# A change to a kernel

A Trainium2 kernel in Tile for eight cores. Each change is traced through the code before it is run; then its result is given, and at the end why.

## The reference

~~~python
import math
import jax, jax.numpy as jnp
from jax import lax
import numpy as np
D_MODEL = 1024
BATCH = 1
SEQ = 512
DEPTH = 2
N_MIXERS = 2
N_CONV = (DEPTH + 1) // 2
N_ATTN = DEPTH // 2
CONV_WIDTH = 31
N_HEADS = 16
HEAD_DIM = D_MODEL // N_HEADS
BLOCK_Q = 128
PEER_HEADS = 8
PEER_DQ = 256
PEER_DQH = PEER_DQ // 2
N_KEYS = 128
N_EXPERTS = N_KEYS * N_KEYS
PEER_TOPK = 16
PEER_CHUNK = 128
ADA_CHUNKS = 6
EPS = 1e-6
kernel_name = 'hybrid_conv_stickbreak_peer_adaln'
def _rmsnorm(x, g):
    x32 = x.astype(jnp.float32)
    y = x32 * lax.rsqrt(jnp.mean(x32 * x32, axis=-1, keepdims=True) + EPS)
    return y.astype(x.dtype) * g
def _layernorm(x, g, b):
    x32 = x.astype(jnp.float32)
    mu = jnp.mean(x32, axis=-1, keepdims=True)
    var = jnp.mean(jnp.square(x32 - mu), axis=-1, keepdims=True)
    y = (x32 - mu) * lax.rsqrt(var + EPS)
    return y.astype(x.dtype) * g + b
def _conformer_conv(h, w_in, b_in, w_dw, b_dw, ln_g, ln_b, w_out, b_out):
    a, gate = jnp.split(h @ w_in + b_in, 2, axis=-1)
    u = a * jax.nn.sigmoid(gate)
    u = lax.conv_general_dilated(
        u, w_dw[:, None, :], window_strides=(1,),
        padding=[(CONV_WIDTH - 1, 0)],
        dimension_numbers=('NWC', 'WIO', 'NWC'),
        feature_group_count=D_MODEL) + b_dw
    u = jax.nn.silu(_layernorm(u, ln_g, ln_b))
    return u @ w_out + b_out
def _stick_breaking_attention(h, w_qkv, w_o):
    B, S, _ = h.shape
    qkv = (h @ w_qkv).reshape(B, S, 3, N_HEADS, HEAD_DIM)
    q = jnp.transpose(qkv[:, :, 0], (0, 2, 1, 3))
    k = jnp.transpose(qkv[:, :, 1], (0, 2, 1, 3))
    v = jnp.transpose(qkv[:, :, 2], (0, 2, 1, 3))
    scale = 1.0 / math.sqrt(HEAD_DIM)
    outs = []
    for blk in range(S // BLOCK_Q):
        q0 = blk * BLOCK_Q
        kend = q0 + BLOCK_Q
        qb = q[:, :, q0:kend]
        kb = k[:, :, :kend]
        vb = v[:, :, :kend]
        z = jnp.einsum('bhqd,bhkd->bhqk', qb, kb).astype(jnp.float32) * scale
        t_idx = q0 + jnp.arange(BLOCK_Q)[:, None]
        s_idx = jnp.arange(kend)[None, :]
        mask = s_idx < t_idx
        log_beta = jax.nn.log_sigmoid(z)
        log_1m = jnp.where(mask, -jax.nn.softplus(z), 0.0)
        log_w = log_beta + lax.cumsum(log_1m, axis=3, reverse=True) - log_1m
        a = jnp.where(mask, jnp.exp(log_w), 0.0).astype(vb.dtype)
        outs.append(jnp.einsum('bhqk,bhkd->bhqd', a, vb))
    o = jnp.concatenate(outs, axis=2)
    o = jnp.transpose(o, (0, 2, 1, 3)).reshape(B, S, N_HEADS * HEAD_DIM)
    return o @ w_o
def _peer(h, w_q, sub_keys, u_tab, v_tab):
    B, S, D = h.shape
    T = B * S
    hf = h.reshape(T, D)
    q = (hf @ w_q).reshape(T, PEER_HEADS, 2, PEER_DQH)
    s = jnp.einsum('thcd,hcnd->thcn', q, sub_keys).astype(jnp.float32)
    top_s, top_i = lax.top_k(s, PEER_TOPK)
    cand = (top_s[:, :, 0, :, None] + top_s[:, :, 1, None, :]).reshape(
        T, PEER_HEADS, PEER_TOPK * PEER_TOPK)
    best_s, best_c = lax.top_k(cand, PEER_TOPK)
    i1 = jnp.take_along_axis(top_i[:, :, 0], best_c // PEER_TOPK, axis=-1)
    i2 = jnp.take_along_axis(top_i[:, :, 1], best_c % PEER_TOPK, axis=-1)
    experts = i1 * N_KEYS + i2
    gates = jax.nn.softmax(best_s, axis=-1).astype(h.dtype)
    n_chunk = T // PEER_CHUNK
    hk = PEER_HEADS * PEER_TOPK
    xs = hf.reshape(n_chunk, PEER_CHUNK, D)
    es = experts.reshape(n_chunk, PEER_CHUNK, hk)
    gs = gates.reshape(n_chunk, PEER_CHUNK, hk)
    def chunk(args):
        xc, ec, gc = args
        u_sel = u_tab[ec]
        act = jax.nn.gelu(jnp.einsum('tkd,td->tk', u_sel, xc), approximate=False) * gc
        return jnp.einsum('tk,tkd->td', act, v_tab[ec])
    y = lax.map(chunk, (xs, es, gs))
    return y.reshape(B, S, D)
def setup_float32(seed: int = 0) -> dict:
    key = jax.random.key(0)
    ks = jax.random.split(key, 24)
    D = D_MODEL
    n = jax.random.normal
    f = jnp.float32
    inv = D ** -0.5
    return {
        'x': n(ks[0], (BATCH, SEQ, D), f),
        'c': n(ks[1], (BATCH, D), f),
        'ada_w': n(ks[2], (DEPTH, D, ADA_CHUNKS * D), f) * (0.5 * inv),
        'ada_b': n(ks[3], (DEPTH, ADA_CHUNKS * D), f) * 0.01,
        'norm_mix_g': 1.0 + 0.02 * n(ks[4], (DEPTH, D), f),
        'norm_ffn_g': 1.0 + 0.02 * n(ks[5], (DEPTH, D), f),
        'cv_w_in': n(ks[6], (N_CONV, D, 2 * D), f) * inv,
        'cv_b_in': n(ks[7], (N_CONV, 2 * D), f) * 0.01,
        'cv_w_dw': n(ks[8], (N_CONV, CONV_WIDTH, D), f) * CONV_WIDTH ** -0.5,
        'cv_b_dw': n(ks[9], (N_CONV, D), f) * 0.01,
        'cv_ln_g': 1.0 + 0.02 * n(ks[10], (N_CONV, D), f),
        'cv_ln_b': n(ks[11], (N_CONV, D), f) * 0.01,
        'cv_w_out': n(ks[12], (N_CONV, D, D), f) * inv,
        'cv_b_out': n(ks[13], (N_CONV, D), f) * 0.01,
        'sb_w_qkv': n(ks[14], (N_ATTN, D, 3 * N_HEADS * HEAD_DIM), f) * inv,
        'sb_w_o': n(ks[15], (N_ATTN, N_HEADS * HEAD_DIM, D), f) * (N_HEADS * HEAD_DIM) ** -0.5,
        'pk_w_q': n(ks[16], (DEPTH, D, PEER_HEADS * PEER_DQ), f) * inv,
        'pk_keys': n(ks[17], (DEPTH, PEER_HEADS, 2, N_KEYS, PEER_DQH), f) * PEER_DQH ** -0.5,
        'pk_u': n(ks[18], (DEPTH, N_EXPERTS, D), f) * inv,
        'pk_v': n(ks[19], (DEPTH, N_EXPERTS, D), f),
        'final_g': 1.0 + 0.02 * n(ks[20], (D,), f),
    }
def reference_float32(x, c, ada_w, ada_b, norm_mix_g, norm_ffn_g, cv_w_in, cv_b_in, cv_w_dw,
              cv_b_dw, cv_ln_g, cv_ln_b, cv_w_out, cv_b_out, sb_w_qkv, sb_w_o,
              pk_w_q, pk_keys, pk_u, pk_v, final_g):
    c_act = jax.nn.silu(c)
    for i in range(DEPTH):
        mod = (c_act @ ada_w[i] + ada_b[i])[:, None, :]
        sh1, sc1, g1, sh2, sc2, g2 = jnp.split(mod, ADA_CHUNKS, axis=-1)
        h = _rmsnorm(x, norm_mix_g[i]) * (1.0 + sc1) + sh1
        j = i // N_MIXERS
        if i % N_MIXERS == 0:
            m = _conformer_conv(h, cv_w_in[j], cv_b_in[j], cv_w_dw[j], cv_b_dw[j],
                                cv_ln_g[j], cv_ln_b[j], cv_w_out[j], cv_b_out[j])
        else:
            m = _stick_breaking_attention(h, sb_w_qkv[j], sb_w_o[j])
        x = x + g1 * m
        h = _rmsnorm(x, norm_ffn_g[i]) * (1.0 + sc2) + sh2
        x = x + g2 * _peer(h, pk_w_q[i], pk_keys[i], pk_u[i], pk_v[i])
    return _rmsnorm(x, final_g)
_drawn_inputs = setup_float32
def setup_float32(seed=0):
    import zlib
    import numpy as np
    out = dict(_drawn_inputs(seed))
    spreads = {}
    factors = {'norm_mix_g': 2.736,
     'cv_b_in': 4.221,
     'cv_b_dw': 3.205,
     'cv_ln_g': 2.922,
     'cv_ln_b': 4.126,
     'cv_b_out': 3.014,
     'final_g': 2.939}
    for name, (base, spread) in spreads.items():
        noise = np.random.default_rng([zlib.crc32(name.encode()), seed]).standard_normal(out[name].shape)
        drawn = base * np.exp(spread * noise) if base else spread * noise
        out[name] = __import__('jax').numpy.asarray(drawn.astype(out[name].dtype))
    for name, factor in factors.items():
        out[name] = (out[name] * factor).astype(out[name].dtype)
    return out
def setup_inputs():
    return {k: jnp.asarray(v).astype(jnp.bfloat16) for k, v in setup_float32(0).items()}
def reference(**inputs):
    out = reference_float32(**{k: v.astype(jnp.float32) for k, v in inputs.items()})
    return jax.tree.map(lambda v: v.astype(jnp.bfloat16), out)
~~~

## The kernel

This version passes the check below. Parts that the changes do not touch are left out, as marked.

~~~python
from concourse import mybir
import concourse.bass as bass
BF = mybir.dt.bfloat16
F16 = mybir.dt.float16
F32 = mybir.dt.float32
I32 = mybir.dt.int32
ALU = mybir.AluOpType
ACTF = mybir.ActivationFunctionType
AX = mybir.AxisListType
ET = mybir.EngineType
S8 = ("core_a", "core_b", "hbm")
GROUPS = [list(range(8))]
EPS = 1e-6
NEG = -3.0e38
SYNC = mybir.DependencyInfo(mybir.DependencyClass.Sync, mybir.DependencyReason.DATA)
def input_shard_spec():
    return {
        "c": (None, S8),
        "ada_w": (None, S8, None),
        "cv_w_dw": (None, None, S8),
        "cv_b_dw": (None, S8),
        "pk_w_q": (None, None, S8),
        "pk_keys": (None, S8, None, None, None),
        "pk_u": (None, S8, None),
        "pk_v": (None, S8, None),
    }
def kernel(tc, ins, outs):
    nc = tc.nc
    out = outs[0]
    V, A, P, T, SP = nc.vector, nc.scalar, nc.gpsimd, nc.tensor, nc.sync
# ... lines 31 to 35 left out
    ):
        def psum(dt=F32, n=None):
            return pp.tile([128, n or (512 if dt == F32 else 1024)], dt, name="ps", tag="ps")
        def exchange(dst, src, **kw):
            with tc.collective(replica_groups=GROUPS, shared_outs=[dst], sems=1) as cc:
                inc = cc.remote_dma_broadcast_einops(dst, src, remote_sem=cc.sems[0], **kw)
                cc.wait_inc(cc.sems[0], inc, acquire=[dst], expected_ns=2500)
        def reduce_exchange(dst, src, pattern):
            with tc.collective(replica_groups=GROUPS, shared_ins=[src], shared_outs=[dst], sems=1) as cc:
                inc = cc.remote_dma_broadcast_einops(dst, src, remote_sem=cc.sems[0], reduce=pattern, op=ALU.add)
                cc.wait_inc(cc.sems[0], inc, acquire=[dst], acquire_for_writing=[src], expected_ns=2500)
        def bc(ap, shape, axis):
            return ap.unsqueeze(axis).to_broadcast(shape)
        flight = []
        def load(out_, in_, depth=2):
            i = SP.dma_start(out=out_, in_=in_)
            if len(flight) >= depth:
                tc.add_manual_dep(i.ins, flight[-depth].ins.name, SYNC, reason="bound the loads in flight")
            flight.append(i)
            return i
        vgm = big.tile([16, 128], BF, name="vgm", offset=65536)
        vgf = big.tile([16, 128], BF, name="vgf", offset=65792)
        vr = cp.tile([34, 128], BF, name="vr")
        vw = cp.tile([32, 128], BF, name="vw")
        cT = cp.tile([128, 1], BF, name="cT")
        def rows(ap):
            return ap.rearrange("(r q) -> r q", q=128)
        A.dma_start(out=cT[:], in_=ins["c"][0, :].rearrange("(p o) -> p o", o=1))
        csig = cp.tile([128, 1], F32, name="csig")
        adab = cp.tile([96, 128], BF, name="adab")
# ... lines 66 to 74 left out
        ada = [big.tile([128, 6144], BF, name=f"ada{l}", offset=81920 + 12288 * l) for l in range(2)]
        def load_ada(l, *parts):
            for i in parts:
                load(ada[l][:, 1024 * i:1024 * i + 1024], ins["ada_w"][l, :, 1024 * i:1024 * i + 1024], depth=3)
        xt = [cp.tile([128, 2, 1024], BF, name=f"xt{h}", tag="ob", bufs=2) for h in range(2)]
        win = big.tile([128, 8, 256], BF, name="win", offset=24576)
        winm = big.tile([128, 8, 256], F16, name="winm", offset=61440)
        xs = [big.tile([32, 1024], BF, name=f"xs{h}", offset=28672 + 2048 * h) for h in range(2)]
        def load_x(h):
            for i in range(2):
                load(xt[h][:, i, :], ins["x"][0, 256 * h + 128 * i:256 * h + 128 * i + 128, :], depth=3)
        load_ada(0, 0, 1)
        load_x(0)
        for g in (1, 0):
            for k in (0, 4):
                load(win[:, k:k + 4, 128 * g:128 * g + 128], ins["cv_w_in"][0, 128 * k:128 * k + 512, bass.ds(pid * 128 + 1024 * g, 128)].rearrange("(k p) f -> p k f", p=128), depth=3)
            if g == 1:
                SP.dma_start(out=vr[32:34, :], in_=ins["cv_b_in"][0].rearrange("(g q) -> g q", q=1024)[:, bass.ds(pid * 128, 128)])
                for (r0, v) in ((0, ins["cv_ln_g"][0, :]), (8, ins["cv_ln_b"][0, :]), (16, ins["cv_b_out"][0, :]), (24, ins["final_g"][:])):
                    SP.dma_start(out=vr[r0:r0 + 8, :], in_=rows(v))
        P.memset(winm[:, 0, 0:1], 0.0)
        load_x(1)
        load_ada(0, 2, 3, 4, 5)
        wo, wq, kn, nat, vt, UT = {}, {}, {}, {}, {}, {}
        RA, RB = 0, 32768
        def load_wo(m, src):
            wo[m] = big.tile([128, 8, 1024], BF, name=f"wo{m}", offset=65536)
            for k in range(8):
                load(wo[m][:, k, :], src[128 * k:128 * k + 128, :], depth=2 if m else 3)
        def load_routing(l):
            wq[l] = cp.tile([128, 8, 256], BF, name="wq")
            for k in (0, 4):
                load(wq[l][:, k:k + 4, :], ins["pk_w_q"][l, 128 * k:128 * k + 512, :].rearrange("(k p) f -> p k f", p=128), depth=2 if l else 3)
            kn[l] = cp.tile([128, 2, 128], BF, name="kn")
            SP.dma_start(out=kn[l][:], in_=ins["pk_keys"][l, 0].rearrange("c n d -> n c d"))
        def load_u(l, *tiles):
            for a in tiles:
                nat[l, a] = big.tile([128, 1024], BF, name=f"nat{l}{a}", offset=(RA if l else RB) + 2048 * a)
                load(nat[l, a][:], ins["pk_u"][l, 128 * a:128 * a + 128, :], depth=2 if l else 3)
        def load_v(l):
            for a in range(16):
                vt[l, a] = big.tile([128, 1024], BF, name=f"vt{l}{a}", offset=(RA if l else RB) + 2048 * a)
                load(vt[l, a][:], ins["pk_v"][l, 128 * a:128 * a + 128, :])
# ... lines 118 to 125 left out
        onesf = cp.tile([128, 128], F32, name="onesf")
        P.memset(onesf[:], 1.0)
        id16 = cp.tile([128, 128], F16, name="id16")
        P.affine_select(out=id16[:], in_=onesf[:], pattern=[[-1, 128]], compare_op=ALU.is_equal, fill=0.0, base=0, channel_multiplier=1)
        idb = cp.tile([128, 128], BF, name="idb")
        V.tensor_copy(idb[:], id16[:])
        mean16 = cp.tile([128, 128], F16, name="mean16")
        V.memset(mean16[:], 1.0 / 1024.0)
        meanb = cp.tile([128, 128], BF, name="meanb")
        V.memset(meanb[:], 1.0 / 1024.0)
        epsc = cp.tile([128, 1], F32, name="epsc")
        P.memset(epsc[:], -0.5)
        u = cp.tile([128, 544], F16, name="u")
        V.memset(u[:, 0:32], 0.0)
        ca = cp.tile([128, 1], F16, name="ca")
        va = cp.tile([128, 128], F32, name="va")
        vc = cp.tile([128, 34], F32, name="vc")
        vwc = cp.tile([128, 32], F32, name="vwc")
        gmix = [va[:, 8 * l:8 * l + 8] for l in range(2)]
        gffn = [va[:, 16 + 8 * l:24 + 8 * l] for l in range(2)]
        lng, lnb, bout, fing = vc[:, 0:8], vc[:, 8:16], vc[:, 16:24], vc[:, 24:32]
        bin0, bin1, wdw, bdw = vc[:, 32:33], vc[:, 33:34], vwc[:, 0:31], vwc[:, 31:32]
        SH = [128, 8, 32]
        def flat(ap):
            return ap.rearrange("p a b -> p (a b)")
        def rsqrt(y, v, n):
            t = cp.tile([128, n], F32, name=f"nt{n}", tag=f"nt{n}", bufs=2)
            w = cp.tile([128, n], F32, name=f"nw{n}", tag=f"nw{n}", bufs=2)
            V.tensor_scalar(out=y.bitcast(I32), in0=v.bitcast(I32), scalar1=-0.5, scalar2=1597463007.0, op0=ALU.mult, op1=ALU.add)
            V.tensor_tensor(out=t[:], in0=y, in1=y, op=ALU.mult)
            V.tensor_scalar(out=y, in0=y, scalar1=0.37480021, scalar2=None, op0=ALU.mult)
            V.tensor_tensor(out=t[:], in0=t[:], in1=v, op=ALU.mult)
            V.scalar_tensor_tensor(out=w[:], in0=t[:], scalar=-3.337006270686025, in1=t[:], op0=ALU.add, op1=ALU.mult)
            V.scalar_tensor_tensor(out=y, in0=w[:], scalar=5.005098142192727, in1=y, op0=ALU.add, op1=ALU.mult)
        M = [None, None]
        msums = {}
        def mod_sums(l, j0, j1, i0=None, i1=None):
            i0, i1 = (j0, j1) if i0 is None else (i0, i1)
            pm = psum()
            if (l, j0) not in msums:
                msums[l, j0] = cp.tile([128, 8 * (j1 - j0)], F32, name=f"ms{l}{j0}")
            for b in range(8 * i0, 8 * i1):
                T.matmul(pm[:, b:b + 1], ada[l][:, 128 * b:128 * b + 128], ca[:], start=b == 8 * i0, stop=True, skip_group_check=True)
            (V.tensor_copy if j0 else A.copy)(msums[l, j0][:, 8 * (i0 - j0):8 * (i1 - j0)], pm[:, 8 * i0:8 * i1])
        def mod_send(l, j0, j1):
            mg = cp.tile([128, 8, 8 * (j1 - j0)], F32, name=f"mg{l}{j0}", tag="mg")
            exchange(mg[:], msums[l, j0][:], repeat="R p j -> S p R j")
            msums[l, j0] = mg
        def mod_use(l, j0, j1):
            mg = msums[l, j0]
            if j0 == 0:
                M[l] = cp.tile([128, 6, 8], F32, name=f"m{l}")
            m = M[l][:, j0:j1, :]
            V.tensor_reduce(out=flat(m), in_=mg[:].rearrange("p r j -> p j r"), axis=AX.X, op=ALU.add)
            V.tensor_tensor(out=flat(m), in0=flat(m), in1=va[:, 32 + 48 * l + 8 * j0:32 + 48 * l + 8 * j1], op=ALU.add)
            for (j, g) in ((1, gmix[l]), (4, gffn[l])):
                if j0 <= j < j1:
                    V.scalar_tensor_tensor(out=M[l][:, j, :], in0=M[l][:, j, :], scalar=1.0, in1=g, op0=ALU.add, op1=ALU.mult)
        def mod(l, name):
            return M[l][:, ("b1", "a1", "g1", "b2", "a2", "g2").index(name), :]
        kT = {}
        def transpose_keys(l):
            kT[l] = cp.tile([128, 2, 128], BF, name="kT")
            ps = psum(BF)
            for c in range(2):
                T.transpose(ps[:, 128 * c:128 * c + 128], kn[l][:, c, :], idb[:])
            V.tensor_copy(flat(kT[l][:]), ps[:, 0:256])
        def transpose_u(l, *tiles):
            for a in tiles:
                UT[l, a] = big.tile([128, 1024], BF, name=f"UT{l}{a}", offset=(RB if l else RA) + 2048 * a)
                ps = psum(BF)
                for c in range(8):
                    T.transpose(ps[:, 128 * c:128 * c + 128], nat[l, a][:, 128 * c:128 * c + 128], idb[:])
                eng = V.tensor_copy if a in ((0, 11, 13, 15) if l else (4, 6, 8)) else A.copy
                eng(UT[l, a][:], ps[:])
        def rstd_of(h, sqb, eng=None):
            pv = psum()
            for k in range(8):
                T.matmul(pv[:, 0:32], meanb[:], sqb[:, k, :], start=k == 0, stop=k == 7)
            ve = cp.tile([128, 32], F32, name=f"ve{h}")
            V.tensor_scalar(out=ve[:], in0=pv[:, 0:32], scalar1=EPS, scalar2=None, op0=ALU.add)
            rs = cp.tile([128, 32], F32, name=f"rs{h}")
            if eng is P:
                P.tensor_tensor(out=rs[:], in0=ve[:], in1=epsc[:].to_broadcast([128, 32]), op=ALU.pow)
            else:
                rsqrt(rs[:], ve[:], 32)
            return rs
        xres = [cp.tile(SH, F32, name=f"xres{h}") for h in range(2)]
        sqx = [cp.tile(SH, BF, name=f"sqx{h}") for h in range(2)]
        xa = [cp.tile(SH, F32, name=f"xa{h}") for h in range(2)]
        hall = [None, None]
        def residual(h, pz, g, j0, j1, square=None):
            n = j1 - j0
            d = cp.tile([128, 8, 32], F32, name=f"dres{h}")
            V.tensor_tensor(out=d[:, j0:j1, :], in0=pz[:, 0:32 * n].rearrange("p (a b) -> p a b", b=32), in1=bc(g[:, j0:j1], [128, n, 32], 2), op=ALU.mult)
            V.tensor_tensor(out=xres[h][:, j0:j1, :], in0=xres[h][:, j0:j1, :], in1=d[:, j0:j1, :], op=ALU.add)
            if square is A:
                A.activation(flat(sqx[h][:, j0:j1, :]), flat(xres[h][:, j0:j1, :]), ACTF.Square)
            else:
                V.tensor_tensor(out=sqx[h][:, j0:j1, :], in0=xres[h][:, j0:j1, :], in1=xres[h][:, j0:j1, :], op=ALU.mult)
        def project_residual(h, src, w, g1, square=None):
            pj = psum()
            for j in range(8):
                for k in range(8):
                    T.matmul(pj[:, 32 * j:32 * j + 32], w[:, k, 128 * j:128 * j + 128], src[:, k, :], start=k == 0, stop=k == 7)
            residual(h, pj, g1, 0, 8, square)
        def normed_gather(h, a, b, mid=None, eng=None):
            V.tensor_tensor(out=xa[h][:], in0=xres[h][:], in1=bc(a, SH, 2), op=ALU.mult)
            if mid:
                mid()
            r = rstd_of(h, sqx[h], eng)
            V.tensor_tensor(out=xa[h][:], in0=xa[h][:], in1=bc(r[:], SH, 1), op=ALU.mult)
            hm = cp.tile(SH, F16, name=f"hm{h}")
            V.tensor_tensor(out=hm[:], in0=xa[h][:], in1=bc(b, SH, 2), op=ALU.add)
            t = cp.tile([128, 8, 256], F16, name=f"hall{h}")
            exchange(t[:], flat(hm[:]), repeat="R p f -> S p R f")
            v = t[:].rearrange("p r (c t) -> p r c t", t=32)
            hall[h] = lambda c: v[:, :, c, :]
        ssq = cp.tile([128, 4], F32, name="ssq")
        rst = cp.tile([128, 4], F32, name="rst")
        fr = [cp.tile([128, 7, 128], F32, name=f"fr{h}", tag="oa", bufs=2) for h in range(2)]
        bb = cp.tile([128, 2], F32, name="bb")
        b1h = cp.tile([128, 8], F16, name="b1h")
        xT = [big.tile([128, 8, 256], BF, name=f"xT{h}", offset=16384 + 4096 * h) for h in range(2)]
        diag = big.tile([128, 31, 128], BF, name="diag", offset=106496)
        gb = cp.tile([128, 8], F32, name="gb")
        def diagonals(eng, k0, k1):
            for k in range(k0, k1):
                if eng is A:
                    A.mul(diag[:, k, :], idb[:], wdw[:, k:k + 1])
                else:
                    V.tensor_scalar(out=diag[:, k, :], in0=idb[:], scalar1=wdw[:, k:k + 1], scalar2=None, op0=ALU.mult)
        def conv_norm(h, tiles=(0, 1)):
            junk = [cp.tile([128, 1024], F16, name="junk", tag="gs", bufs=2) for _ in range(2)]
            s = ssq[:, 2 * h:2 * h + 2]
            for i in tiles:
                A.activation(junk[i][:], xt[h][:, i, :], ACTF.Square, scale=1.0 / 32.0, accum_out=s[:, i:i + 1])
        def conv_rstd(h):
            s = ssq[:, 2 * h:2 * h + 2]
            P.tensor_scalar(out=s, in0=s, scalar1=EPS, scalar2=None, op0=ALU.add)
            P.tensor_tensor(out=rst[:, 2 * h:2 * h + 2], in0=s, in1=epsc[:].to_broadcast([128, 2]), op=ALU.pow)
        def conv_rows(h):
            ps = psum()
            for i in range(2):
                V.tensor_scalar(out=fr[h][:, i, :], in0=idb[:], scalar1=rst[:, 2 * h + i:2 * h + i + 1], scalar2=None, op0=ALU.mult)
                T.matmul(ps[:, 128 * i:128 * i + 128], onesf[:], fr[h][:, i, :], start=True, stop=True)
            A.copy(fr[h][:, 2:4, :], ps[:, 0:256].rearrange("p (a b) -> p a b", b=128))
        def conv_transpose(h, mid=None):
            for i, eng in ((0, A.copy if h else V.tensor_copy), (1, V.tensor_copy)):
                ps = psum(BF)
                for c in range(8):
                    T.transpose(ps[:, 128 * c:128 * c + 128], xt[h][:, i, 128 * c:128 * c + 128], idb[:])
                eng(xT[h][:, :, 128 * i:128 * i + 128], ps[:].rearrange("p (c t) -> p c t", t=128))
                if i == 0 and mid:
                    mid()
        def conv_weights(g):
            for k in range(8):
                s = slice(128 * g, 128 * g + 128)
                if k % 4 == 3:
                    A.mul(winm[:, k, s], win[:, k, s], mod(0, "a1")[:, k:k + 1])
                else:
                    V.tensor_scalar(out=winm[:, k, s], in0=win[:, k, s], scalar1=mod(0, "a1")[:, k:k + 1], scalar2=None, op0=ALU.mult)
        def conv_bias():
            ps = psum()
            for g in range(2):
                for k in range(8):
                    T.matmul(ps[:, g:g + 1], win[:, k, 128 * g:128 * g + 128], b1h[:, k:k + 1], start=k == 0, stop=k == 7)
            V.tensor_tensor(out=bb[:], in0=ps[:, 0:2], in1=vc[:, 32:34], op=ALU.add)
        pg = {}
        def conv_in(h, g):
            pg[g] = psum()
            for n1, k in enumerate((0, 1, 2, 4, 5, 3, 6, 7)):
                T.matmul(pg[g][:, 0:256], winm[:, k, 128 * g:128 * g + 128], xT[h][:, k, :], start=n1 == 0, stop=n1 == 7)
        def conv_scaled(h, g):
            dst = flat(fr[h][:, 4:6, :]) if g else sg2[h]
            V.tensor_tensor(out=dst, in0=pg[g][:, 0:256], in1=flat(fr[h][:, 2:4, :]), op=ALU.mult)
            if g:
                A.activation(dst, dst, ACTF.Sigmoid, bias=bb[:, 1:2])
            else:
                V.scalar_tensor_tensor(out=u[:, 32 + 256 * h:288 + 256 * h], in0=dst, scalar=bb[:, 0:1], in1=flat(fr[h][:, 4:6, :]), op0=ALU.add, op1=ALU.mult)
        sg2 = [flat(fr[h][:, 0:2, :]) for h in range(2)]
        cvr = {}
        dw = {}
        def conv_dw(h, k0=0, k1=31):
            if k0 == 0:
                dw[h] = psum()
            pc = dw[h]
            for k in range(k0, k1):
                T.matmul(pc[:, 0:256], diag[:, k, :], u[:, 256 * h + 2 + k:256 * h + 258 + k], start=k == 0, stop=k == 30)
            if k1 < 31:
                return
            cvs = cp.tile([128, 256], F16, name=f"cvs{h}")
            A.activation(cvs[:], pc[:, 0:256], ACTF.Identity, bias=bdw)
            cvr[h] = cp.tile(SH, F16, name=f"cvr{h}")
            exchange(cvr[h][:], cvs[:].rearrange("p (s t) -> p s t", t=32), rearrange="R p S f -> S p R f")
        xsT = {}
        def conv_residual_in(h):
            ps = psum(BF)
            xsT[h] = ps
            for k in range(8):
                T.transpose(ps[:, 32 * k:32 * k + 32], xs[h][:, 128 * k:128 * k + 128], idb[0:32, 0:32])
        def conv_residual_add(h):
            ps = xsT[h]
            V.tensor_tensor(out=xres[h][:], in0=ps[:, 0:256].rearrange("p (a b) -> p a b", b=32), in1=bc(gb[:], SH, 2), op=ALU.add)
        xc, yh = {}, {}
        def conv_ln_mean(h):
            pmu = psum()
            for k in range(8):
                T.matmul(pmu[:, 0:32], mean16[:], cvr[h][:, k, :], start=k == 0, stop=k == 7)
            xc[h] = xa[h]
            V.tensor_tensor(out=xc[h][:], in0=cvr[h][:], in1=bc(pmu[:, 0:32], SH, 1), op=ALU.subtract)
            A.activation(flat(sqx[h][:]), flat(xc[h][:]), ACTF.Square)
            V.tensor_tensor(out=xc[h][:], in0=xc[h][:], in1=bc(lng, SH, 2), op=ALU.mult)
        def conv_ln_norm(h, mid=None):
            rs = rstd_of(h, sqx[h])
            if mid:
                mid()
            V.tensor_tensor(out=xc[h][:], in0=xc[h][:], in1=bc(rs[:], SH, 1), op=ALU.mult)
        def conv_ln_act(h, mid=None):
            V.tensor_tensor(out=xc[h][:], in0=xc[h][:], in1=bc(lnb, SH, 2), op=ALU.add)
            if mid:
                mid()
            ysg = cp.tile(SH, F32, name=f"dres{h}")
            A.activation(flat(ysg[:]), flat(xc[h][:]), ACTF.Sigmoid)
            yh[h] = cp.tile(SH, F16, name=f"hm{h}")
            V.tensor_tensor(out=yh[h][:], in0=xc[h][:], in1=ysg[:], op=ALU.mult)
        iota7 = cp.tile([128, 128], I32, name="iota7")
        code = cp.tile([128, 2, 69], I32, name="code")
        iotan = cp.tile([128, 128, 16], F16, name="iotan")
        nones = cp.tile([128, 128], F16, name="nones")
        ntri = cp.tile([128, 128], F16, name="ntri")
        cmask = cp.tile([128, 128], F16, name="cmask")
        nmask = cp.tile([128, 128], F16, name="nmask")
        def late_constants():
            P.iota(code[:, :, 0:32], pattern=[[0, 2], [16, 2], [1, 16]], base=0, channel_multiplier=0)
            P.iota(code[:, :, 32:47], pattern=[[0, 2], [16, 3], [1, 5]], base=32, channel_multiplier=0)
            P.iota(code[:, :, 47:69], pattern=[[0, 2], [16, 11], [1, 2]], base=80, channel_multiplier=0)
            for g in range(4):
                P.iota(iotan[:, 32 * g:32 * g + 32, :], pattern=[[1, 32], [0, 16]], base=32 * g, channel_multiplier=0, allow_small_or_imprecise_dtypes=True)
            P.memset(nones[:], -1.0)
            P.affine_select(out=ntri[:], in_=nones[:], pattern=[[-1, 128]], compare_op=ALU.is_ge, fill=0.0, base=0, channel_multiplier=1)
            P.affine_select(out=cmask[:], in_=onesf[:], pattern=[[1, 128]], compare_op=ALU.is_gt, fill=0.0, base=0, channel_multiplier=-1)
            P.tensor_scalar(out=nmask[:], in0=cmask[:], scalar1=1.0, scalar2=60000.0, op0=ALU.subtract, op1=ALU.mult)
        sk, tops, best, rt, RT, onehot, act, gr, yr = {}, {}, {}, {}, {}, {}, {}, {}, {}
        def scores(l, h, fill):
# ... lines 371 to 374 left out
            qT = cp.tile([128, 2, 256], F16, name=f"qT{h}")
            A.copy(flat(qT[:]), pq[:])
            fill()
            sk[h] = cp.tile([128, 4, 128], F32, name=f"sk{h}")
# ... lines 379 to 385 left out
        def choose(l, h):
            tops = cp.tile([128, 2, 2, 16], F32, name=f"tops{h}")
# ... lines 388 to 394 left out
            cand = cp.tile([128, 2, 69], F32, name=f"cand{h}")
            for (i0, ni, nj, s0) in ((0, 2, 16, 0), (2, 3, 5, 32), (5, 11, 2, 47)):
                shp = [128, 2, ni, nj]
                V.tensor_tensor(
                    out=cand[:, :, s0:s0 + ni * nj].rearrange("p h (i j) -> p h i j", j=nj),
                    in0=bc(tops[:, :, 0, i0:i0 + ni], shp, 3), in1=bc(tops[:, :, 1, 0:nj], shp, 2), op=ALU.add)
            V.scalar_tensor_tensor(out=cand[:].bitcast(I32), in0=cand[:].bitcast(I32), scalar=-256, in1=code[:], op0=ALU.bitwise_and, op1=ALU.bitwise_or)
            best = cp.tile([128, 2, 16], F32, name=f"best{h}")
            ti = cp.tile([128, 2, 2, 16], I32, name=f"ti{h}")
            tif = cp.tile([128, 2, 2, 16], F16, name=f"tif{h}")
# ... lines 405 to 412 left out
            rt[h] = cp.tile([128, 3, 32], F16, name=f"rt{h}")
            df = cp.tile([128, 2, 16], F32, name=f"df{h}")
            V.tensor_tensor(out=df[:], in0=best[:], in1=best[:, :, 0:1].to_broadcast([128, 2, 16]), op=ALU.subtract)
            ex = cp.tile([128, 2, 16], F32, name=f"ex{h}")
            A.activation(flat(ex[:]), flat(df[:]), ACTF.Exp)
            rk = cp.tile([128, 2, 32], I32, name=f"rk{h}")
# ... lines 419 to 421 left out
            rkf = cp.tile([128, 2, 32], F16, name=f"rkf{h}")
            V.tensor_copy(rkf[:], rk[:])
            shp = [128, 2, 16, 16]
            ohr = [cp.tile(shp, F16, name=f"ohr{c}") for c in range(2)]
# ... lines 426 to 429 left out
            zs = cp.tile([128, 2], F32, name=f"zs{h}")
            V.tensor_reduce(out=zs[:], in_=ex[:], axis=AX.X, op=ALU.add)
            for c in range(2):
                with nc.allow_low_precision(reason="sum of one nonzero integer below 128"):
                    V.tensor_reduce(out=rt[h][:, 1 + c, :].rearrange("p (h k) -> p h k", k=16), in_=ohr[c][:].rearrange("p h r k -> p h k r"), axis=AX.X, op=ALU.add)
            rz = cp.tile([128, 2], F32, name=f"rz{h}")
            V.reciprocal(rz[:], zs[:])
            V.tensor_tensor(out=rt[h][:, 0, :].rearrange("p (a b) -> p a b", b=16), in0=ex[:], in1=bc(rz[:], [128, 2, 16], 2), op=ALU.mult)
        def send_choices(l, h):
            pr = psum(F16)
            for v in range(3):
                for i in range(2):
                    T.transpose(pr[0:16, 0:768].rearrange("p (s v t) -> p s v t", v=3, t=32)[:, 4 * i:4 * i + 4, v, :], rt[h][:, v, 16 * i:16 * i + 16], id16[:])
            rs16 = cp.tile([16, 8, 96], F16, name="rs16")
            V.tensor_copy(flat(rs16[:]), pr[0:16, 0:768])
            RT[h] = cp.tile([128, 96], F16, name=f"RT{h}")
            exchange(RT[h][:], rs16[:], rearrange="R k S f -> S (R k) f")
        def onehots(l, h):
            gate, i1v, i2v = RT[h][:, 0:32], RT[h][:, 32:64], RT[h][:, 64:96]
            i1i = cp.tile([128, 2, 32], I32, name="i1i")
            ob = [cp.tile([128, 128, 16], F16, name="ob", tag="ob", bufs=2) for _ in range(2)]
# ... lines 451 to 455 left out
            i1f = cp.tile([128, 2, 32], F16, name="i1f")
            V.tensor_copy(i1f[:], i1i[:])
            ohi = cp.tile([128, 16, 32], F16, name="ohi")
            olo = cp.tile([128, 8, 32], F16, name="olo")
# ... lines 460 to 463 left out
            for p in range(2):
                if p:
                    V.tensor_tensor(out=ob[p][:], in0=iotan[:], in1=bc(i2v[:, 16:32], shp, 1), op=ALU.is_equal)
                oa = cp.tile(shp, F16, name="oa", tag="oa", bufs=2)
# ... lines 468 to 472 left out
        def gates(l, h, p):
            ob, oa = onehot[h, p]
            gs = cp.tile([128, 8, 16, 16], F16, name="gs", tag="gs", bufs=2)
# ... lines 476 to 482 left out
            if p == 0:
                gr[h] = big.tile([128, 2, 8, 16, 16], F16, name=f"gr{l}{h}", offset=98304 + 8192 * h)
            exchange(gr[h][:, p].rearrange("p r i t -> p r (i t)"), gs[:].rearrange("p r i t -> p r (i t)"), rearrange="R p S f -> S p R f")
        def expert_in(l, h, p):
            if p == 0:
                act[h] = big.tile([128, 16, 256], F16, name=f"act{l}{h}", offset=81920 + 8192 * h)
            pu = psum()
            for b in range(2):
                for c in range(8):
                    T.matmul(pu[:, 256 * b:256 * b + 256], UT[l, 2 * p + b][:, 128 * c:128 * c + 128], hall[h](c), start=c == 0, stop=c == 7)
            A.activation(flat(act[h][:, 2 * p:2 * p + 2, :]), pu[:], ACTF.Gelu)
        def weigh(l, h):
            for a in range(0, 16, 2):
                for b in range(2):
                    av = act[h][:, a + b, :].rearrange("p (s q t) -> p s q t", q=2, t=16)
                    V.tensor_tensor(out=av, in0=av, in1=gr[h][:, :, :, a + b, :].rearrange("p q s t -> p s q t"), op=ALU.mult)
        def expert_out(l, h, j, n, last):
            yp = yr[h, "out"] if (h, "out") in yr else None
            if yp is None:
                yp = cp.tile([128, 8, 4, 32], F16, name="yp", tag=f"yp{h}", bufs=1 + h)
# ... lines 503 to 520 left out
            if last:
# ... lines 522 to 524 left out
                if summed:
                    t = cp.tile([128, 32 * m], F16, name=f"yq{h}", tag=f"yq{h}", bufs=2)
                    reduce_exchange(t[:], src, "R p S f -> S p f")
                else:
                    t = cp.tile([128, 8, 32 * m], F16, name=f"yr{h}", tag=f"yr{h}", bufs=2)
# ... lines 530 to 532 left out
        def reduce_out(l, h, j0):
            t, m, summed = yr[h, "in", j0]
            pz = t
            if not summed:
                pz = psum()
                for r in range(8):
                    T.matmul(pz[:, 0:32 * m], id16[:], t[:, r, :], start=r == 0, stop=r == 7)
            residual(h, pz, mod(l, "g2"), j0, j0 + m)
        qk, vv, zt, spt, et = {}, {}, {}, {}, {}
        wqkv = cp.tile([128, 8, 384], BF, name="wqkv")
        attn_off = [98304]
        def attn_tile(cols, name):
            t = big.tile([128, cols], F16, name=name, offset=attn_off[0])
            attn_off[0] += 2 * cols
            return t
        def attn_qkv(h):
# ... lines 549 to 558 left out
            vT = cp.tile([128, 256], F16, name="vT")
# ... lines 560 to 565 left out
        def blocks(h):
            own = [(2 * h, 0, 256, 0), (2 * h + 1, 256, 128, 128)]
            return [own] if h == 0 else [[(0, 0, 256, 0), (1, 256, 256, 0)], own]
# ... lines 569 to 597 left out
        def attn_values(h):
            oT = cp.tile([128, 256], F16, name=f"cvs{h}")
            for hd in range(2):
                lo = 64 * hd
                po = psum()
                flatb = [(b, x) for b, bl in enumerate(blocks(h)) for x in bl]
                for n1, (b, (s, c0, n, t0)) in enumerate(flatb):
                    T.matmul(po[lo:lo + 64, t0:256], vv[s // 2][:, 128 * (s % 2) + lo:128 * (s % 2) + lo + 64], et[h, hd, b][:, c0:c0 + n], start=n1 == 0, stop=n1 == len(flatb) - 1, skip_group_check=True)
                V.tensor_copy(oT[lo:lo + 64, :], po[lo:lo + 64, 0:256])
            orr[h] = cp.tile(SH, F16, name=f"cvr{h}")
            exchange(orr[h][:], oT[:].rearrange("p (s t) -> p s t", t=32), rearrange="R p S f -> S p R f")
        pfin = {}
        idf = big.tile([128, 128], F32, name="idf", offset=65536)
        same = big.tile([128, 4, 32], F32, name="same", offset=66048)
        fgt = big.tile([128, 2, 128], BF, name="fgt", offset=66560)
        def output_constants():
            P.affine_select(out=idf[:], in_=onesf[:], pattern=[[-1, 128]], compare_op=ALU.is_equal, fill=0.0, base=0, channel_multiplier=1)
            V.tensor_reduce(out=same[:, 0, :], in_=idf[:].rearrange("p (j t) -> p t j", t=32), axis=AX.X, op=ALU.add)
            V.tensor_scalar(out=same[:, 0, :], in0=same[:, 0, :], scalar1=1.0 / 1024.0, scalar2=None, op0=ALU.mult)
            V.tensor_copy(same[:, 1:4, :], bc(same[:, 0, :], [128, 3, 32], 1))
            for j in range(4):
                SP.dma_start(out=fgt[32 * j:32 * j + 32, :, :], in_=ins["final_g"][:].rearrange("(q j p) -> j q p", j=4, p=128)[j].unsqueeze(0).to_broadcast([32, 2, 128]))
        def output_begin(h):
            for q in range(2):
                pfin[h, q] = psum()
                T.matmul(pfin[h, q][:, 0:128], flat(xres[h][:, 4 * q:4 * q + 4, :]), idf[:], start=True, stop=False, skip_group_check=True)
        def output_add(h, j0):
            t, m, summed = yr[h, "in", j0]
            q, lo = j0 // 4, 32 * (j0 % 4)
            dst = pfin[h, q][lo:lo + 32 * m, 0:128]
            for r in range(1 if summed else 8):
                T.matmul(dst, t[:] if summed else t[:, r, :], id16[:], start=False, stop=True, skip_group_check=True)
        fss = {}
        def output_squares(h, q):
            if q == 0:
                fss[h] = cp.tile([128, 2], F32, name=f"fss{h}")
            sq = cp.tile([128, 128], F32, name=f"fsq{h}", tag="junkf", bufs=1)
            A.activation(sq[:], pfin[h, q][:, 0:128], ACTF.Square, accum_out=fss[h][:, q:q + 1])
        def output(h):
            pm = psum()
            for q in range(2):
                T.matmul(pm[:, 0:1], flat(same[:]), fss[h][:, q:q + 1], start=q == 0, stop=q == 1)
            ve = cp.tile([128, 1], F32, name=f"fve{h}")
            V.tensor_scalar(out=ve[:], in0=pm[:, 0:1], scalar1=EPS, scalar2=None, op0=ALU.add)
            rs = cp.tile([128, 1], F32, name=f"frs{h}")
            P.tensor_tensor(out=rs[:], in0=ve[:], in1=epsc[:], op=ALU.pow)
            os_ = [cp.tile([128, 128], BF, name=f"os{h}{q}", tag=f"os{q}", bufs=1) for q in range(2)]
            oall = [big.tile([32, 8, 4, 128], BF, name=f"oall{h}{q}", offset=32768 + 16384 * h + 8192 * q) for q in range(2)]
            for q in range(2):
                V.scalar_tensor_tensor(out=os_[q][:], in0=pfin[h, q][:, 0:128], scalar=rs[:], in1=fgt[:, q, :], op0=ALU.mult, op1=ALU.mult)
            with tc.collective(replica_groups=GROUPS, shared_outs=[o[:] for o in oall], sems=2) as cc:
                inc = [cc.remote_dma_broadcast_einops(oall[q][:], os_[q][:], remote_sem=cc.sems[q], repeat="R (j t) f -> S t R j f", sizes={"t": 32}) for q in range(2)]
                for q in range(2):
                    cc.wait_inc(cc.sems[q], inc[q], acquire=[oall[q][:]], expected_ns=2500)
            for q in range(2):
                SP.dma_start(out=out[0, 256 * h:256 * h + 256, 512 * q:512 * q + 512].rearrange("(r t) d -> t r d", t=32), in_=oall[q][:].rearrange("t r j f -> t r (j f)"))
        def warm(n):
            ps = psum()
            for _ in range(n):
                T.matmul(ps[:, 0:128], mean16[:], mean16[:], start=True, stop=True)
        with tc.manual_schedule(engines={ET.PE}):
            with tc.manual_schedule(engines={ET.Activation, ET.DVE, ET.Pool}):
                V.tensor_tensor(out=ca[:], in0=csig[:], in1=cT[:], op=ALU.mult)
                mod_sums(0, 0, 2)
                mod_send(0, 0, 2)
                def vectors():
                    ps = psum(BF)
                    T.transpose(ps[:, 0:16], vgm[:], idb[0:16, 0:16])
                    T.transpose(ps[:, 32:128], adab[:], idb[0:96, 0:96])
                    conv_norm(0, (0,))
                    A.copy(va[:, 0:16], ps[:, 0:16])
                    A.copy(va[:, 32:128], ps[:, 32:128])
                    mod_use(0, 0, 2)
                    V.tensor_copy(b1h[:], mod(0, "b1"))
                conv_transpose(0, vectors)
                conv_norm(0, (1,))
                ps = psum(BF)
                T.transpose(ps[:, 0:32], vw[:], idb[0:32, 0:32])
                T.transpose(ps[:, 32:48], vgf[:], idb[0:16, 0:16])
                V.tensor_copy(vwc[:], ps[:, 0:32])
                V.tensor_copy(va[:, 16:32], ps[:, 32:48])
                conv_rstd(0)
                for k in range(15, 31, 4):
                    P.tensor_tensor(out=diag[:, k:k + 4, :], in0=bc(idb[:], [128, 4, 128], 1), in1=bc(wdw[:, k:k + 4], [128, 4, 128], 2), op=ALU.mult)
                P.iota(iota7[:], pattern=[[1, 128]], base=0, channel_multiplier=0)
                warm(8)
                conv_weights(1)
                conv_in(0, 1)
                conv_rows(0)
                ps = psum(BF)
                T.transpose(ps[:, 0:34], vr[:], idb[0:34, 0:34])
                conv_weights(0)
                V.tensor_copy(vc[:], ps[:, 0:34])
                conv_bias()
                conv_scaled(0, 1)
                conv_in(0, 0)
                diagonals(A, 9, 15)
                diagonals(V, 0, 5)
                conv_scaled(0, 0)
                conv_transpose(1)
                warm(6)
                diagonals(V, 5, 9)
                conv_norm(1)
                conv_rstd(1)
                conv_dw(0)
                conv_in(1, 1)
                conv_rows(1)
                conv_scaled(1, 1)
                conv_in(1, 0)
                conv_scaled(1, 0)
                mod_sums(0, 2, 6)
                conv_residual_in(0)
                conv_ln_mean(0)
                mod_send(0, 2, 6)
                conv_dw(1, 0, 4)
                conv_ln_norm(0)
                conv_dw(1, 4, 27)
                def mid():
                    mod_use(0, 2, 6)
                    V.tensor_tensor(out=gb[:], in0=bout, in1=mod(0, "g1"), op=ALU.mult)
                conv_ln_act(0, mid)
                conv_dw(1, 27, 31)
                conv_residual_add(0)
                project_residual(0, yh[0], wo[0], mod(0, "g1"), A)
                conv_residual_in(1)
                normed_gather(0, mod(0, "a2"), mod(0, "b2"), lambda: transpose_u(0, 0, 1))
                conv_residual_add(1)
                transpose_u(0, 2, 3)
                conv_ln_mean(1)
                transpose_u(0, 4)
                transpose_keys(0)
                transpose_u(0, 5, 6)
                conv_ln_norm(1)
                transpose_u(0, 7, 8)
                conv_ln_act(1)
                late_constants()
            def peer_start(l, hooks):
                scores(l, 0, lambda: expert_in(l, 0, 0))
                if 3 not in hooks or l:
                    choose(l, 0)
                for p in range(6):
                    if p:
                        expert_in(l, 0, p)
                    if p in hooks:
                        hooks[p]()
            def peer_front(l):
                expert_in(l, 0, 6)
                if l == 0:
                    mod_sums(1, 0, 6, 2, 4)
                    expert_in(l, 0, 7)
                send_choices(l, 0)
                onehots(l, 0)
                if l == 0:
                    mod_sums(1, 0, 6, 4, 6)
                else:
                    expert_in(l, 0, 7)
                scores(l, 1, lambda: expert_in(l, 1, 0))
                choose(l, 1)
                if l == 0:
                    mod_send(1, 0, 6)
                    mod_use(1, 0, 6)
                expert_in(l, 1, 1)
                gates(l, 0, 0)
                expert_in(l, 1, 2)
                gates(l, 0, 1)
                expert_in(l, 1, 3)
                expert_in(l, 1, 4)
                expert_in(l, 1, 5)
                if l == 0:
                    send_choices(l, 1)
                weigh(l, 0)
                expert_in(l, 1, 6)
                if l == 1:
                    send_choices(l, 1)
                onehots(l, 1)
                expert_in(l, 1, 7)
            def peer_out_a(l):
                expert_out(l, 0, 0, 2, False)
                gates(l, 1, 0)
                expert_out(l, 0, 2, 2, True)
                gates(l, 1, 1)
                expert_out(l, 0, 4, 2, False)
                weigh(l, 1)
                expert_out(l, 0, 6, 2, True)
            def hook0():
                transpose_u(0, 9, 10)
            def hook1():
                project_residual(1, yh[1], wo[0], mod(0, "g1"))
                transpose_u(0, 11)
            def hook2():
                normed_gather(1, mod(0, "a2"), mod(0, "b2"))
                choose(0, 0)
                transpose_u(0, 12, 13)
# ... lines 791 to 832 left out
            def finish_attention():
                project_residual(1, orr[1], wo[1], mod(1, "g1"))
            def both_sums():
                attn_sums(1, 0)
                attn_sums(1, 1)
# ... lines 838 to 863 left out
~~~

## The check

Each version is built for the chip and then run in the instruction-level simulator with its race detector on. The run must end, and the outputs must be finite and agree with the reference within bounds. A version can fail by a data race, a semaphore race, a deadlock, NaN or inf, wrong values, a read of memory that it has not written, or a refusal by the build. The simulator fills memory that was never written with NaN and refuses most reads of bytes that still belong to an earlier tile. Tile gives a tile its slot at its first write; tiles of one tag take their slots in the order in which the code first writes them, while other ready work may be reordered; a deadlock over slots is found when the kernel is built. The race detector takes semaphore waits and drains, with what follows from them, as order. Queue order serves between TensorE's matmuls and transposes, except in the row-tile case below; on another engine it does not order a compute instruction's write after an earlier compute instruction's read, whatever the distance. It also counts as data races, when nothing orders them, two engines on one PSUM bank and 32-partition quadrant, reads included; two matmuls from different row tiles of one tiling mode into one bank and quadrant; and two Pool instructions in which different Q7 cores both read or both write the same 16 partitions, the cores being counted from each operand's start partition. A wait on an engine's compute instruction covers its earlier compute instructions. Most reads of SBUF or PSUM bytes last written under another tensor's name are refused, padding included.

## Change 1, to the kernel above

~~~diff
--- before.py
+++ after.py
@@ -264,11 +264,13 @@
             s = ssq[:, 2 * h:2 * h + 2]
             P.tensor_scalar(out=s, in0=s, scalar1=EPS, scalar2=None, op0=ALU.add)
             P.tensor_tensor(out=rst[:, 2 * h:2 * h + 2], in0=s, in1=epsc[:].to_broadcast([128, 2]), op=ALU.pow)
-        def conv_rows(h):
+        def conv_rows(h, mid=None):
             ps = psum()
             for i in range(2):
                 V.tensor_scalar(out=fr[h][:, i, :], in0=idb[:], scalar1=rst[:, 2 * h + i:2 * h + i + 1], scalar2=None, op0=ALU.mult)
                 T.matmul(ps[:, 128 * i:128 * i + 128], onesf[:], fr[h][:, i, :], start=True, stop=True)
+            if mid:
+                mid()
             A.copy(fr[h][:, 2:4, :], ps[:, 0:256].rearrange("p (a b) -> p a b", b=128))
         def conv_transpose(h, mid=None):
             for i, eng in ((0, A.copy if h else V.tensor_copy), (1, V.tensor_copy)):
@@ -285,12 +287,11 @@
                     A.mul(winm[:, k, s], win[:, k, s], mod(0, "a1")[:, k:k + 1])
                 else:
                     V.tensor_scalar(out=winm[:, k, s], in0=win[:, k, s], scalar1=mod(0, "a1")[:, k:k + 1], scalar2=None, op0=ALU.mult)
-        def conv_bias():
+        def conv_bias(g):
             ps = psum()
-            for g in range(2):
-                for k in range(8):
-                    T.matmul(ps[:, g:g + 1], win[:, k, 128 * g:128 * g + 128], b1h[:, k:k + 1], start=k == 0, stop=k == 7)
-            V.tensor_tensor(out=bb[:], in0=ps[:, 0:2], in1=vc[:, 32:34], op=ALU.add)
+            for k in range(8):
+                T.matmul(ps[:, 0:1], win[:, k, 128 * g:128 * g + 128], b1h[:, k:k + 1], start=k == 0, stop=k == 7)
+            V.tensor_tensor(out=bb[:, g:g + 1], in0=ps[:, 0:1], in1=vc[:, 32 + g:33 + g], op=ALU.add)
         pg = {}
         def conv_in(h, g):
             pg[g] = psum()
@@ -674,23 +675,25 @@
                 ps = psum(BF)
                 T.transpose(ps[:, 0:32], vw[:], idb[0:32, 0:32])
                 T.transpose(ps[:, 32:48], vgf[:], idb[0:16, 0:16])
-                V.tensor_copy(vwc[:], ps[:, 0:32])
-                V.tensor_copy(va[:, 16:32], ps[:, 32:48])
+                psr = psum(BF)
+                T.transpose(psr[:, 0:34], vr[:], idb[0:34, 0:34])
                 conv_rstd(0)
+                warm(8)
+                conv_weights(1)
+                def small():
+                    V.tensor_copy(vwc[:], ps[:, 0:32])
+                    V.tensor_copy(va[:, 16:32], ps[:, 32:48])
+                    V.tensor_copy(vc[:], psr[:, 0:34])
+                    conv_weights(0)
+                conv_in(0, 1)
+                conv_rows(0, small)
                 for k in range(15, 31, 4):
                     P.tensor_tensor(out=diag[:, k:k + 4, :], in0=bc(idb[:], [128, 4, 128], 1), in1=bc(wdw[:, k:k + 4], [128, 4, 128], 2), op=ALU.mult)
                 P.iota(iota7[:], pattern=[[1, 128]], base=0, channel_multiplier=0)
-                warm(8)
-                conv_weights(1)
-                conv_in(0, 1)
-                conv_rows(0)
-                ps = psum(BF)
-                T.transpose(ps[:, 0:34], vr[:], idb[0:34, 0:34])
-                conv_weights(0)
-                V.tensor_copy(vc[:], ps[:, 0:34])
-                conv_bias()
+                conv_bias(1)
                 conv_scaled(0, 1)
                 conv_in(0, 0)
+                conv_bias(0)
                 diagonals(A, 9, 15)
                 diagonals(V, 0, 5)
                 conv_scaled(0, 0)
@@ -703,14 +706,14 @@
                 conv_in(1, 1)
                 conv_rows(1)
                 conv_scaled(1, 1)
+                conv_residual_in(0)
+                conv_ln_mean(0)
                 conv_in(1, 0)
                 conv_scaled(1, 0)
                 mod_sums(0, 2, 6)
-                conv_residual_in(0)
-                conv_ln_mean(0)
                 mod_send(0, 2, 6)
-                conv_dw(1, 0, 4)
                 conv_ln_norm(0)
+                conv_dw(1, 0, 27)
                 conv_dw(1, 4, 27)
                 def mid():
                     mod_use(0, 2, 6)
~~~

### Trace

1. Hunks in the diff's order.
 - `conv_rows(h, mid=None)`: calls `mid()` between the two matmuls into its bank and `A.copy(fr[h][:, 2:4, :], ...)`.
 - `conv_bias(g)`: one column per call. It takes its own tag "ps" tile, writes `bb[:, g:g + 1]` and reads `vc[:, 32 + g:33 + g]`.
 - Main sequence, first part: a new tile `psr` takes the transpose of `vr`. The copies to `vwc`, `va[:, 16:32]` and `vc`, and `conv_weights(0)`, move into `small()`. The Pool `diag` products and `iota7` move after `conv_rows(0, small)`. `conv_bias(1)` comes before `conv_scaled(0, 1)`, and `conv_bias(0)` after `conv_in(0, 0)`.
 - Main sequence, second part: `conv_residual_in(0)` and `conv_ln_mean(0)` move ahead of `conv_in(1, 0)`. `conv_dw(1, 0, 4)` is removed, and `conv_dw(1, 0, 27)` is inserted after `conv_ln_norm(0)`, before the kept `conv_dw(1, 4, 27)`.

2. Is anything in `small()` read before it is written? `small` runs inside `conv_rows(0, small)`, so `vwc` is written in code order before the Pool products that read `wdw[:, k:k + 4]`. Tile tracks that read-after-write and emits the semaphore between DVE and Pool. `vc` is written there too, before `conv_bias(1)` reads `vc[:, 33:34]`. `va[:, 16:32]` feeds `gffn`, first used in `mod_use(0, 2, 6)`, much later. `winm` columns 0:128 are written in `small` by ACT (k = 3, 7) and DVE (the rest), before `conv_in(0, 0)` reads them. This closes.

3. Does the engine order make a cycle? The tensor queue runs: transposes into `ps` and `psr`, `warm(8)`, `conv_in(0, 1)`, two matmuls of `conv_rows`, `conv_bias(1)`, `conv_in(0, 0)`, `conv_bias(0)`. DVE runs: `conv_weights(1)`, two `fr` scalings, the three copies, `conv_weights(0)`, then the add to `bb`. ACT runs the two `A.mul` of g=1, two of g=0, then the copy of `fr`. The `fr` matmuls need the DVE scalings and `rst` from Pool's `conv_rstd(0)`, which stands ahead of the Pool products. The DVE copies need only transposes issued earlier. `vr` is loaded by SP transfers that wait on earlier loads alone. No arrow points back.

4. PSUM slots: the tiles still awaiting a reader at the `conv_rows` point are `ps`, `psr`, `pg[1]` and the rows tile, with the `warm` tile having no reader. The pool's count is among the left-out lines, so the total is not formed. However, the readers of `ps` and `psr` stand in `small`, ahead of the next tile, that of `conv_bias(1)`, so their release depends on nothing later than the work in step 3. Every `psum()` tile is a bank of its own, so the split bias does not create a shared bank.

5. Split bias. For g=1, eight matmuls use `win[:, k, 128:256]` and `b1h`, with start at k=0. The DVE add takes one PSUM input and one SBUF input of shape [128, 1], which is legal. `conv_scaled(0, 1)` reads `bb[:, 1:2]` as the sigmoid bias. `bb[:, 0:1]` is written by `conv_bias(0)`, ahead of `conv_scaled(0, 0)`. Both columns have a writer before their first reader, and half 1 reuses them unchanged. It closes.

6. Moved layer norm. `conv_ln_mean(0)` makes the tensor queue wait for `cvr[0]`, filled by the exchange inside `conv_dw(0)`. Every core issues that exchange before reaching this wait, and nothing a peer needs for it sits behind the wait. `lng` is `vc[:, 0:8]`, written in `small`. The `xsT[0]` bank lives until `conv_residual_add(0)`, as the code order states. `pg[1]` of half 1 is read by `conv_scaled(1, 1)` before the moved block, and `pg[0]` is produced after it. `conv_scaled(1, 0)` still writes `u[:, 288:544]` before `conv_dw(1, ...)` is issued. No fault here.

7. Depthwise taps of half 1. The calls are now `conv_dw(1, 0, 27)`, `conv_dw(1, 4, 27)`, `conv_dw(1, 27, 31)`. First call: `k0 == 0`, so `dw[1] = psum()`; the taps k = 0, 1, 2, ..., 26 are issued, with `start=k == 0` true at k=0 only, and `if k1 < 31: return`.
 Second call: `k0 = 4` keeps the same `dw[1]`. It issues k = 4, 5, ..., 15, ..., 26, each with start False and stop False.
 Third call: k = 27 to 30, stop at 30, then the copy to `cvs`.

8. Does the second pass overwrite or add? The Trainium skill's PSUM page says a matmul without the first-of-group flag adds where the written bit is set. The first call set those bits on columns 0:256, and no start matmul touches that bank in between, since other tiles hold other banks. So taps 4 to 26, 23 of the 31, enter twice. The sum is 31 + 23 = 54 products. The old code gave 4 + 23 + 4 = 31, each once.

9. Does the build or detector object first? The matmuls are all on TensorE in one full tile position, reading `diag` and `u` that already have writers. The group is open from k=0 to k=30 in one bank. The addition is legal, so no refusal and no race follow from it.

10. Could the layer norm hide the doubling? It removes a common factor, but taps 0 to 3 and 27 to 30 keep weight 1 while the rest have weight 2. With equal-variance taps the correlation with the true sum is 54 / sqrt(31 × (8 + 92)) = 54 / 55.7, about 0.97. The normalised rows are therefore off by about a quarter of their size. This holds for tokens 256 to 511. The error passes through `yh[1]`, `project_residual(1, ...)` and the residual, then shifts the expert choice in both layers, and reaches attention in layer 1. Nothing divides by a vanishing quantity, and the fp16 `cvs` roughly doubles in size, far from overflow, so the values stay finite.

11. Forecast. The reordering of constants, bias and layer norm closes by tracked dependencies and by code order. The remaining fault is certain on every schedule: `conv_dw(1, 0, 27)` followed by `conv_dw(1, 4, 27)` accumulates 23 taps twice. The run should end, with finite but wrong outputs for the second half of the tokens, well beyond rounding error.

Verdict before the run: it gives wrong values (chance of passing: 3 in 100).

### Result

The version gave wrong values.

~~~text
AssertionError: relative error 1.593312e-01 > 2e-2
assert 0.15933118874874722 < 0.02
~~~

## Trying a fix

Step 7 of the trace already found this fault: the relative error 1.593312e-01 against the bound 2e-2 is the doubled weight of taps 4 to 26 in `dw[1]`. A repair must issue each tap once; dropping the kept `conv_dw(1, 4, 27)` preserves the change's single run after `conv_ln_norm(0)`.

~~~diff
--- before.py
+++ after.py
@@ -715,5 +715,4 @@
                 conv_ln_norm(0)
                 conv_dw(1, 0, 27)
-                conv_dw(1, 4, 27)
                 def mid():
                     mod_use(0, 2, 6)
~~~

The calls left are `conv_dw(1, 0, 27)` and `conv_dw(1, 27, 31)`: 27 + 4 = 31 taps, each once, one start at k = 0 and one stop at k = 30. The patch adds no tile and no instruction. What remains is the risk in the moved parts, such as a race or a schedule fault that wrong values hid; the failing run got as far as the comparison of values, which makes that unlikely. Chance of passing: 93 in 100.

The patched version passed the check.

The run confirms that issuing each tap once brings the outputs within bounds and that the moved parts pass this check together; no run tested a moved hunk alone, and the patched version was not run on a chip. The patch cures the fault and gives up no part of the change. Another place to mend is the inserted line: as `conv_dw(1, 0, 4)` in front of the kept `conv_dw(1, 4, 27)`, it would also give each tap once (not run).

## Why change 1 failed

The rule comes from the PSUM page of the Trainium skill: a matmul without the first-of-group flag adds where the written bit is set, so a tap range issued again is summed again. Before the change, `conv_dw(1, 0, 4)` stood before `conv_ln_norm(0)`, and its range ended where that of `conv_dw(1, 4, 27)` began. By the same page a chip would add twice as well (not run).

The trace in hindsight. The forecast of wrong values was right, by the real cause. Steps 7 and 8 decided it, and both hold. Recounted: 4 + 23 + 4 = 31, 8 + 92 = 100, and 54 / 55.7 is about 0.97.

Both runs ended with a comparison of values, so the slot count that step 4 left open (the pool size is left out) led to no deadlock, and step 9's expectation of no refusal and no race report holds for both. The patched version's pass bears out steps 2 to 6 for the moved parts taken together. The size in step 10 rests on assumed equal tap variance; the message gives one error over the output and does not test that quarter directly.

To carry over. When an accumulation loop is split into calls over tap ranges and a call is moved or widened, list the ranges in order and check that they cover each tap exactly once; a range repeated without a start flag while the group is still open adds again and nothing but the comparison objects.
